# A change to a kernel

A Trainium2 kernel in Tile. Each change is traced through the code before it is run; then its result is given, and at the end why.

## The inputs

From the reference program:

~~~python
D_MODEL = 2048
BATCH = 1
SEQ = 512
DEPTH = 1
CHUNK = 64
QUERY_BLOCK = 128
D_MIX = D_MODEL
SB_WIDTH = D_MIX // 2
SB_HEADS = 8
SB_HEAD_DIM = SB_WIDTH // SB_HEADS
GLA_VALUE_WIDTH = D_MIX - SB_WIDTH
GLA_HEADS = 4
GLA_KEY_WIDTH = GLA_VALUE_WIDTH // 2
GLA_HEAD_K = GLA_KEY_WIDTH // GLA_HEADS
GLA_HEAD_V = GLA_VALUE_WIDTH // GLA_HEADS
GLA_GATE_RANK = 16
GLA_GATE_TAU = 16.0
NORM_EPS = 1e-6
SPLIT_SIZES = (SB_WIDTH, SB_WIDTH, SB_WIDTH, SB_WIDTH,
               GLA_KEY_WIDTH, GLA_KEY_WIDTH, GLA_VALUE_WIDTH,
               GLA_VALUE_WIDTH, GLA_GATE_RANK)
IN_WIDTH = sum(SPLIT_SIZES)
kernel_name = "hybrid_stickbreaking_gla_block"
_drawn_inputs = setup_inputs
def setup_inputs(seed: int = 0) -> dict:
    key = jax.random.key(seed)
    ks = jax.random.split(key, 11)
    f32 = jnp.float32
    x = jax.random.normal(ks[0], (BATCH, SEQ, D_MODEL), f32)
    norm_gain = 1.0 + 0.02 * jax.random.normal(ks[1], (DEPTH, D_MODEL), f32)
    w_in = jax.random.normal(ks[2], (DEPTH, D_MODEL, IN_WIDTH), f32) * D_MODEL ** -0.5
    sb_q_gain = 1.0 + 0.02 * jax.random.normal(ks[3], (DEPTH, SB_HEAD_DIM), f32)
    sb_k_gain = 1.0 + 0.02 * jax.random.normal(ks[4], (DEPTH, SB_HEAD_DIM), f32)
    sb_o_gain = 1.0 + 0.02 * jax.random.normal(ks[5], (DEPTH, SB_WIDTH), f32)
    gla_w_alpha = jax.random.normal(ks[6], (DEPTH, GLA_GATE_RANK, GLA_KEY_WIDTH), f32) * GLA_GATE_RANK ** -0.5
    gla_b_alpha = 0.1 * jax.random.normal(ks[7], (DEPTH, GLA_KEY_WIDTH), f32)
    gla_o_gain = 1.0 + 0.02 * jax.random.normal(ks[8], (DEPTH, GLA_VALUE_WIDTH), f32)
    w_out = jax.random.normal(ks[9], (DEPTH, D_MIX, D_MODEL), f32) * (0.5 * D_MIX ** -0.5)
    return {"x": x, "norm_gain": norm_gain, "w_in": w_in, "sb_q_gain": sb_q_gain,
            "sb_k_gain": sb_k_gain, "sb_o_gain": sb_o_gain, "gla_w_alpha": gla_w_alpha,
            "gla_b_alpha": gla_b_alpha, "gla_o_gain": gla_o_gain, "w_out": w_out}
def setup_inputs(seed=0):
    import zlib
    import numpy as np
    out = dict(_drawn_inputs(seed))
    spreads = {}
    factors = {'norm_gain': 5.157,
     'sb_q_gain': 8.0,
     'sb_k_gain': 8.0,
     'sb_o_gain': 8.0,
     'gla_b_alpha': 6.373,
     'gla_o_gain': 8.0}
    for name, (base, spread) in spreads.items():
        noise = np.random.default_rng([zlib.crc32(name.encode()), seed]).standard_normal(out[name].shape)
        drawn = base * np.exp(spread * noise) if base else spread * noise
        out[name] = __import__('jax').numpy.asarray(drawn.astype(out[name].dtype))
    for name, factor in factors.items():
        out[name] = (out[name] * factor).astype(out[name].dtype)
    return out
~~~

## The kernel

This version passes the check below. Lines that stand in the diff are not repeated here, as marked.

~~~python
from contextlib import ExitStack
import concourse.bass as bass
import concourse.tile as tile
from concourse import mybir
from concourse._compat import with_exitstack
F32 = mybir.dt.float32
F32R = mybir.dt.float32r
AF = mybir.ActivationFunctionType
ALU = mybir.AluOpType
PSUM = bass.MemoryType.PSUM
P = 128
S = 512
D = 2048
NK = D // P
NB = S // P
KU = 2
NU = NK // KU
NG_IN = 14
NG_OUT = 4
SBH = 8
GH = 4
RANK = 16
EPS = 1e-6
# ... lines 24 to 35 stand in the diff
    work = ctx.enter_context(tc.tile_pool(name="work", bufs=1))
    small = ctx.enter_context(tc.tile_pool(name="small", bufs=1))
# ... lines 38 to 49 stand in the diff
        return small.tile([P, n], F32, name=name, tag=f"sm{n}", bufs=16)
    def urgent():
        return tc.high_priority(offset=URGENT)
    turn = [0]
    def evac(dst, src, scale=None):
        turn[0] ^= 1
        if turn[0]:
            if scale is None:
                nc.scalar.copy(dst, src)
            else:
                nc.scalar.activation(dst, src, AF.Copy, scale=scale)
        elif scale is None:
            nc.vector.tensor_copy(dst, src)
        else:
            nc.vector.tensor_scalar(dst, src, scale, None, ALU.mult)
    def blocked(ap, n=NB):
        return ap.rearrange("p (b c) -> p b c", b=n)
    def spread(ap, n, c):
        return ap.rearrange("p (b o) -> p b o", o=1).broadcast_to([P, n, c])
    def weight_unit(src, tag):
        with urgent():
            st = wpool.tile([P, KU, S], F32, name=f"st_{tag}", tag="st", bufs=2)
            nc.sync.dma_start(st, src)
            hi = wpool.tile([P, KU, S], F32R, name=f"hi_{tag}", tag="hi", bufs=3)
            nc.scalar.copy(hi, st)
# ... lines 75 to 83 stand in the diff
                    k = u * KU + i
                    js = slice(j * P, (j + 1) * P)
                    first, last = k == 0, k == NK - 1
                    if tmajor:
                        terms = [(a_hi[k][:, js], hi[:, i, :]), (a_hi[k][:, js], lo[:, i, :]),
                                 (a_lo[k][:, js], hi[:, i, :])]
                    else:
# ... lines 91 to 124 stand in the diff
        nc.scalar.activation(y, y, AF.Exp, scale=-0.5)
        t = sm(f"t_{tag}", n)
        nc.vector.tensor_tensor(t, y, y, ALU.mult)
        nc.vector.scalar_tensor_tensor(t, t, -0.5, v, ALU.mult, ALU.mult)
        r = sm(f"r_{tag}", n)
        nc.vector.scalar_tensor_tensor(r, t, 1.5, y, ALU.add, ALU.mult)
        return r
    def rstd_of(ss, n, d, tag):
# ... lines 133 to 252 stand in the diff
                nc.vector.tensor_scalar(t, kvs[b], gm[h][:, b:b + 1], None, ALU.mult)
            else:
# ... lines 255 to 260 stand in the diff
            o = ptile(f"o{h}_{half}")
            for c in range(2):
# ... lines 263 to 271 stand in the diff
                b = half * 2 + c
# ... lines 273 to 299 stand in the diff
            with urgent():
                evac(t, acc[j])
            for h in range(4):
                junk = work.tile([P, P], F32, name=f"jq_{tag}{j}{h}", tag="junkq", bufs=1)
                nc.scalar.activation(junk, t[:, h * P:(h + 1) * P], AF.Square,
                                     accum_out=ss[:, j * 4 + h:j * 4 + h + 1])
            ns.append(t)
        v = sm(f"v_{tag}", 16)
        nc.vector.tensor_tensor(blocked(v), blocked(ss), spread(rstd2, NB, 4), ALU.mult)
        nc.vector.tensor_scalar(v, v, EPS, None, ALU.add)
        r = rsqrt(v, 16, tag)
# ... lines 311 to 325 stand in the diff
        nc.vector.tensor_tensor(lo, t, hi.bitcast(F32), ALU.subtract)
        return hi, lo, t
# ... lines 328 to 340 stand in the diff
        nc.scalar.activation(e, e, AF.Ln, bias=1.0)
        sp = e
        nc.vector.scalar_tensor_tensor(sp, ps, 0.0, e, ALU.max, ALU.add)
        for d in diag:
            ds = slice(d * P, (d + 1) * P)
            nc.gpsimd.affine_select(out=sp[:, ds], in_=sp[:, ds], compare_op=ALU.is_gt, fill=0.0,
                                    base=0, pattern=[[-1, P]], channel_multiplier=1)
        cs = wk(f"cs_{tag}")
        nc.vector.tensor_tensor_scan(cs[:, ::-1], rst[:, ::-1], sp[:, ::-1], 0.0, ALU.mult, ALU.add)
        nc.vector.tensor_tensor(cs, ps, cs, ALU.subtract)
        for d in diag:
            ds = slice(d * P, (d + 1) * P)
# ... lines 353 to 373 stand in the diff
            junk = work.tile([P, P], F32, name=f"ja{h}{tb}", tag="junkq", bufs=1)
# ... lines 375 to 413 stand in the diff
        for j in range(4):
            et = e0 + j
            z = wk(f"gz{et}")
            with urgent():
                nc.vector.tensor_tensor(z, acc[j], rbc, ALU.mult)
            e = wk(f"ge{et}")
            nc.scalar.activation(e, z, AF.Abs)
            nc.scalar.activation(e, e, AF.Exp, scale=-1.0)
            nc.scalar.activation(e, e, AF.Ln, bias=1.0)
# ... lines 423 to 445 stand in the diff
    t = w.reshape(NK, P, n, S)
    if order is not None:
        t = t[order]
    t = t.reshape(NU, KU, P, n, S).transpose(3, 0, 2, 1, 4)
    return np.ascontiguousarray(t)
def kernel(x, norm_gain, w_in, sb_q_gain, sb_k_gain, sb_o_gain, gla_w_alpha,
           gla_b_alpha, gla_o_gain, w_out):
    import numpy as np
    import concourse.bacc as bacc
    from concourse.bass_utils import run_bass_kernel_spmd
    a = np.asarray
    w = a(w_in)[0]
    rows = [a(norm_gain)[0].reshape(16, P), a(sb_q_gain)[0].reshape(1, P), a(sb_k_gain)[0].reshape(1, P),
            a(sb_o_gain)[0].reshape(8, P), a(gla_b_alpha)[0].reshape(4, P), a(gla_o_gain)[0].reshape(8, P)]
    arrays = {
        "x": np.ascontiguousarray(a(x)[0]),
        "xT": np.ascontiguousarray(a(x)[0].T),
        "w_in": _tiled(w[:, :NG_IN * S]),
        "w_lr": np.ascontiguousarray(w[:, NG_IN * S:].reshape(NK, P, RANK).transpose(1, 0, 2)),
        "w_alpha": np.ascontiguousarray(a(gla_w_alpha)[0]),
        "vecs": np.ascontiguousarray(np.concatenate(rows, 0).T),
        "w_out": _tiled(a(w_out)[0], list(range(8, 16)) + list(range(8))),
    }
    nc = bacc.Bacc("TRN2", target_bir_lowering=False, num_devices=1)
    args = [nc.dram_tensor(f"in_{k}", v.shape, mybir.dt.from_np(v.dtype), kind="ExternalInput").ap()
            for k, v in arrays.items()]
    o = nc.dram_tensor("out_0", (S, D), F32, kind="ExternalOutput").ap()
    with tile.TileContext(nc) as tc:
        body(tc, *args, o)
    r = run_bass_kernel_spmd(nc, [{f"in_{k}": v for k, v in arrays.items()}], core_ids=[0])
    return r.results[0]["out_0"].reshape(1, S, D)
~~~

## The check

Each version is built for the chip and then run in the instruction-level simulator with its race detector on. The run must end, and the outputs must be finite and agree with the reference within bounds. A version can fail by a data race, a semaphore race, a deadlock, NaN or inf, wrong values, a read of memory that it has not written, or a refusal by the build. The simulator fills memory that was never written with NaN and refuses most reads of bytes that still belong to an earlier tile. Tile gives a tile its slot at its first write; tiles of one tag take their slots in the order in which the code first writes them, while other ready work may be reordered; a deadlock over slots is found when the kernel is built.

## Change 1, to the kernel above

~~~diff
--- before.py
+++ after.py
@@ -24,12 +24,40 @@
 INV_TAU = 1.0 / 16.0
 HD_SCALE = float(P) ** -0.5
 V_NG, V_GQ, V_GK, V_GO, V_BA, V_GGO, NV = 0, 16, 17, 18, 26, 30, 38
-NWK, NRING = 10, 26
+NWK, NWT, NRING = 8, 6, 26
 URGENT = 1500
+LAT_W = 12.0
+class Sides:
+    def __init__(self):
+        self.t = 0.0
+        self.chains = []
+    def spawn(self, gen):
+        c = [gen, None, self.t]
+        self.chains.append(c)
+        self.advance(c)
+    def advance(self, c):
+        try:
+            y = next(c[0])
+        except StopIteration:
+            self.chains.remove(c)
+            return
+        c[1], c[2] = (y, self.t) if callable(y) else (None, self.t + y)
+    def step(self):
+        for c in self.chains:
+            if c[2] <= self.t and (c[1] is None or c[1]()):
+                self.advance(c)
+                return
+    def until(self, cond):
+        while not cond():
+            t = self.t
+            self.step()
+            if self.t == t:
+                self.t += 0.5
+    def idle(self):
+        return not self.chains
 @with_exitstack
 def body(ctx: ExitStack, tc: tile.TileContext, x, xT, w_in, w_lr, w_alpha, vecs, w_out, out):
     nc = tc.nc
-    nc.scalar.preload_act_table_set("natural_log_exp_and_others")
     const = ctx.enter_context(tc.tile_pool(name="const", bufs=1))
     hpool = ctx.enter_context(tc.tile_pool(name="hpool", bufs=1))
     wpool = ctx.enter_context(tc.tile_pool(name="wpool", bufs=1))
@@ -38,12 +66,29 @@
     ring = ctx.enter_context(tc.tile_pool(name="ring", bufs=1))
     pacc = ctx.enter_context(tc.tile_pool(name="pacc", bufs=4, space=PSUM))
     pside = ctx.enter_context(tc.tile_pool(name="pside", bufs=4, space=PSUM))
+    ctx.enter_context(tc.manual_schedule(engines={mybir.EngineType.PE}))
+    side = Sides()
+    def mm(o, l, r, **kw):
+        n = r.free_size()
+        slow = 4.0 if l.dtype == F32 or n < 256 else 1.0
+        side.t += n * slow * 0.422e-3
+        nc.tensor.matmul(o, l, r, **kw)
+    def transpose(o, i):
+        side.t += 0.109
+        nc.tensor.transpose(o, i, ident)
     def ptile(name):
         return pside.tile([P, S], F32, name=name, tag="side")
     def wk(name, dt=F32):
         return work.tile([P, S], dt, name=name, tag="wk", bufs=NWK)
+    held = [0]
     def rt(name, dt=F32):
+        held[0] += 1
+        assert held[0] <= NRING, name
         return ring.tile([P, S], dt, name=name, tag="ring", bufs=NRING)
+    def drop(n):
+        held[0] -= n
+    def room(n):
+        return lambda: held[0] + n <= NRING
     def spl(name):
         return work.tile([P, S], F32R, name=name, tag="spl", bufs=8)
     def sm(name, n):
@@ -75,9 +120,11 @@
             lo = wpool.tile([P, KU, S], F32R, name=f"lo_{tag}", tag="lo", bufs=3)
             nc.vector.tensor_tensor(lo, st, hi.bitcast(F32), ALU.subtract)
         return hi, lo
-    def product(src, a_hi, a_lo, tmajor, tag):
+    def product(src, a_hi, a_lo, tmajor, tag, before=None):
         acc = [pacc.tile([P, S], F32, name=f"acc_{tag}_{j}", tag="acc") for j in range(4)]
         for u in range(NU):
+            if before is not None:
+                before(u)
             hi, lo = weight_unit(src[u], f"{tag}_{u}")
             for j in range(4):
                 for i in range(KU):
@@ -91,34 +138,36 @@
                         terms = [(hi[:, i, js], a_hi[k]), (hi[:, i, js], a_lo[k]),
                                  (lo[:, i, js], a_hi[k])]
                     for n, (l, r) in enumerate(terms):
-                        nc.tensor.matmul(acc[j], l, r, start=first and n == 0, stop=last and n == 2)
+                        mm(acc[j], l, r, start=first and n == 0, stop=last and n == 2)
+                if u < NU - 1 or j == 3:
+                    side.step()
         return acc
+    with urgent():
+        nc.scalar.preload_act_table_set("natural_log_exp_and_others")
     vec = const.tile([P, NV], F32, name="vec")
-    nc.scalar.dma_start(vec, vecs)
     h_hi = [hpool.tile([P, S], F32R, name=f"h_hi{k}") for k in range(NK)]
     h_lo = [hpool.tile([P, S], F32R, name=f"h_lo{k}") for k in range(NK)]
-    with urgent():
-        for k in range(NK):
-            xk = rt(f"xk{k}")
-            nc.scalar.dma_start(xk, xT[k * P:(k + 1) * P, :])
-            g = vec[:, V_NG + k:V_NG + k + 1]
-            nc.scalar.activation(h_hi[k], xk, AF.Copy, scale=g)
-            nc.vector.scalar_tensor_tensor(h_lo[k], xk, g, h_hi[k].bitcast(F32), ALU.mult, ALU.subtract)
+    def load_h(u):
+        with urgent():
+            for k in range(u * KU, (u + 1) * KU):
+                xk = ring.tile([P, S], F32, name=f"xk{k}", tag="ring", bufs=NRING)
+                nc.sync.dma_start(xk, xT[k * P:(k + 1) * P, :])
+                if k == 0:
+                    nc.scalar.dma_start(vec, vecs)
+                g = vec[:, V_NG + k:V_NG + k + 1]
+                nc.scalar.activation(h_hi[k], xk, AF.Copy, scale=g)
+                nc.vector.scalar_tensor_tensor(h_lo[k], xk, g, h_hi[k].bitcast(F32), ALU.mult, ALU.subtract)
     ident = const.tile([P, P], F32, name="ident")
     nc.gpsimd.memset(ident, 1.0)
     nc.gpsimd.affine_select(out=ident, in_=ident, compare_op=ALU.is_equal, fill=0.0,
                             base=0, pattern=[[-1, P]], channel_multiplier=1)
-    ones = const.tile([P, S], F32, name="ones")
-    nc.gpsimd.memset(ones, 1.0)
-    blk = const.tile([P, S], F32, name="blk")
-    nc.gpsimd.memset(blk, 1.0)
-    nc.gpsimd.memset(blocked(blk)[:, :, 0:1], 0.0)
-    rstB = const.tile([P, S], F32, name="rstB")
-    nc.gpsimd.memset(rstB, 1.0)
-    nc.gpsimd.memset(rstB[:, 383:384], 0.0)
-    rstC = const.tile([P, S], F32, name="rstC")
-    nc.gpsimd.memset(rstC, 1.0)
-    nc.gpsimd.memset(rstC[:, 255:256], 0.0)
+    runs = const.tile([P, 2 * S], F32, name="runs")
+    nc.gpsimd.memset(runs, 1.0)
+    nc.gpsimd.memset(runs[:, S - 1:S], 0.0)
+    whole = runs[:, S:2 * S]
+    rstB = runs[:, P:P + S]
+    rstC = runs[:, 2 * P:2 * P + S]
+    ones = runs[:, S:S + P]
     def rsqrt(v, n, tag):
         y = sm(f"y_{tag}", n)
         nc.scalar.activation(y, v, AF.Ln)
@@ -133,120 +182,143 @@
         v = sm(f"v_{tag}", n)
         nc.vector.tensor_scalar(v, ss, 1.0 / d, EPS, ALU.mult, ALU.add)
         return rsqrt(v, n, tag)
-    ss16 = sm("ssx", 16)
-    for j in range(NB):
-        for i in range(4):
-            xt = rt(f"xt{j}_{i}")
-            nc.gpsimd.dma_start(xt, x[j * P:(j + 1) * P, i * S:(i + 1) * S])
-            nc.scalar.activation(xt, xt, AF.Square, accum_out=ss16[:, j * 4 + i:j * 4 + i + 1])
-    ss4 = sm("ssx4", NB)
-    nc.vector.tensor_reduce(ss4, blocked(ss16), mybir.AxisListType.X, ALU.add)
     rstd = const.tile([P, NB], F32, name="rstd")
-    nc.vector.tensor_copy(rstd, rstd_of(ss4, NB, D, "x"))
     rstd2 = const.tile([P, NB], F32, name="rstd2")
-    nc.vector.scalar_tensor_tensor(rstd2, rstd, 1.0 / P, rstd, ALU.mult, ALU.mult)
     rbc = const.tile([P, S], F32, name="rbc")
-    ps = ptile("rbc_ps")
-    for j in range(NB):
-        dg = work.tile([P, P], F32, name=f"dg{j}", tag="dg", bufs=2)
-        nc.vector.tensor_scalar(dg, ident, rstd[:, j:j + 1], None, ALU.mult)
-        nc.tensor.matmul(ps[:, j * P:(j + 1) * P], ones[:, 0:P], dg, start=True, stop=True)
-    nc.vector.tensor_copy(rbc, ps)
-    def by_token(src, tag):
-        acc = product(src, h_hi, h_lo, True, tag)
+    gqs = const.tile([P, 1], F32, name="gqs")
+    gk = vec[:, V_GK:V_GK + 1]
+    def x_norm():
+        ss16 = sm("ssx", 16)
+        for j in range(NB):
+            for i in range(4):
+                xt = wk(f"xt{j}_{i}")
+                nc.sync.dma_start(xt, x[j * P:(j + 1) * P, i * S:(i + 1) * S])
+                nc.scalar.activation(xt, xt, AF.Square, accum_out=ss16[:, j * 4 + i:j * 4 + i + 1])
+        ss4 = sm("ssx4", NB)
+        nc.vector.tensor_reduce(ss4, blocked(ss16), mybir.AxisListType.X, ALU.add)
+        nc.vector.tensor_copy(rstd, rstd_of(ss4, NB, D, "x"))
+        nc.vector.scalar_tensor_tensor(rstd2, rstd, 1.0 / P, rstd, ALU.mult, ALU.mult)
+        nc.vector.tensor_scalar(gqs, vec[:, V_GQ:V_GQ + 1], HD_SCALE, None, ALU.mult)
+        dgs = []
+        for j in range(NB):
+            dg = work.tile([P, P], F32, name=f"dg{j}", tag="dg", bufs=2)
+            nc.vector.tensor_scalar(dg, ident, rstd[:, j:j + 1], None, ALU.mult)
+            dgs.append(dg)
+            if j % 2:
+                yield 30.0 if j == 1 else 1.0
+                if j == 1:
+                    ps = ptile("rbc_ps")
+                for jj in (j - 1, j):
+                    mm(ps[:, jj * P:(jj + 1) * P], ones, dgs[jj], start=True, stop=True)
+        nc.vector.tensor_copy(rbc, ps)
+        done.add("rbc")
+    done = set()
+    qe, ke, gm = [], [], []
+    def decays():
+        lr_st = wk("lr_st")
+        nc.sync.dma_start(lr_st[:, 0:NK * RANK], w_lr)
+        wa = rt("wa")
+        nc.gpsimd.memset(wa, 0.0)
+        nc.sync.dma_start(wa[0:RANK, :], w_alpha)
+        nc.sync.dma_start(wa[RANK:2 * RANK, :], w_alpha)
+        blk = rt("blk")
+        nc.gpsimd.memset(blk, 1.0)
+        nc.gpsimd.memset(blocked(blk)[:, :, 0:1], 0.0)
+        lws = []
+        for q in range(4):
+            lw = spl(f"lr_w{q}")
+            nc.gpsimd.memset(lw.bitcast(F32), 0.0)
+            lw4 = blocked(lw)
+            src = lr_st[:, q * 4 * RANK:(q + 1) * 4 * RANK].rearrange("p (k r) -> p k r", k=4)
+            nc.scalar.copy(lw4[:, :, 0:RANK], src)
+            nc.vector.tensor_tensor(lw4[:, :, RANK:2 * RANK], src, lw4[:, :, 0:RANK].bitcast(F32), ALU.subtract)
+            lws.append(lw)
+        yield 40.0
+        yield lambda: "rbc" in done
+        ps = ptile("lr_ps")
+        for k in range(NK):
+            w = lws[k // 4][:, (k % 4) * P:(k % 4 + 1) * P]
+            mm(ps, w, h_hi[k], start=k == 0, stop=False)
+            mm(ps, w, h_lo[k], start=False, stop=k == NK - 1)
+            if k % 4 == 3 and k < NK - 1:
+                yield 0.0
+        lrT = wk("lrT")
+        nc.vector.tensor_tensor(lrT, ps, rbc, ALU.mult)
+        yield 2.5
+        for h in range(GH):
+            ps = ptile(f"lg{h}")
+            mm(ps, wa[:, h * P:(h + 1) * P], lrT, start=True, stop=True)
+            lg = wk(f"lgs{h}")
+            nc.scalar.activation(lg, ps, AF.Identity, bias=vec[:, V_BA + h:V_BA + h + 1])
+            e = wk(f"lge{h}")
+            nc.scalar.activation(e, lg, AF.Abs)
+            nc.scalar.activation(e, e, AF.Exp, scale=-1.0)
+            nc.scalar.activation(e, e, AF.Ln, bias=1.0)
+            nc.vector.scalar_tensor_tensor(lg, lg, 0.0, e, ALU.min, ALU.subtract)
+            cum = e
+            nc.vector.tensor_tensor_scan(cum, blk, lg, 0.0, ALU.mult, ALU.add)
+            mid = blocked(cum)[:, :, 63:64]
+            am = sm(f"amid{h}", NB)
+            nc.scalar.activation(am.rearrange("p (b o) -> p b o", o=1), mid, AF.Exp, scale=INV_TAU)
+            cp = lg
+            nc.vector.tensor_tensor(blocked(cp), blocked(cum), mid.broadcast_to([P, NB, P]), ALU.subtract)
+            qe_h, ke_h = rt(f"qe{h}"), rt(f"ke{h}")
+            nc.scalar.activation(qe_h, cp, AF.Exp, scale=INV_TAU)
+            nc.scalar.activation(ke_h, cp, AF.Exp, scale=-INV_TAU)
+            g = sm(f"gm{h}", 3)
+            nc.vector.tensor_tensor(g.rearrange("p (b o) -> p b o", o=1), blocked(qe_h)[:, 0:3, P - 1:P],
+                                    am[:, 1:4].rearrange("p (b o) -> p b o", o=1), ALU.mult)
+            nc.vector.scalar_tensor_tensor(qe_h, qe_h, HD_SCALE, rbc, ALU.mult, ALU.mult)
+            nc.vector.tensor_tensor(ke_h, ke_h, rbc, ALU.mult)
+            qe.append(qe_h), ke.append(ke_h), gm.append(g)
+            if h == GH - 1:
+                drop(2)
+            if h < GH - 1:
+                yield 3.0
+        done.add("decays")
+    def by_token(src, tag, before=None):
+        acc = product(src, h_hi, h_lo, True, tag, before)
         v = []
+        side.until(room(NB))
         for j in range(NB):
             t = rt(f"{tag}_{j}")
             with urgent():
                 evac(t, acc[j], rstd[:, j:j + 1])
             v.append(t)
         return v
-    gv = [by_token(w_in[10], "gv0")]
-    lr_st = wk("lr_st")
-    nc.scalar.dma_start(lr_st[:, 0:NK * RANK], w_lr)
-    wa = rt("wa")
-    nc.gpsimd.memset(wa, 0.0)
-    nc.scalar.dma_start(wa[0:RANK, :], w_alpha)
-    nc.scalar.dma_start(wa[RANK:2 * RANK, :], w_alpha)
-    ps = ptile("lr_ps")
-    for q in range(4):
-        lw = wk(f"lr_w{q}", F32R)
-        nc.gpsimd.memset(lw.bitcast(F32), 0.0)
-        lw4 = blocked(lw)
-        src = lr_st[:, q * 4 * RANK:(q + 1) * 4 * RANK].rearrange("p (k r) -> p k r", k=4)
-        nc.scalar.copy(lw4[:, :, 0:RANK], src)
-        nc.vector.tensor_tensor(lw4[:, :, RANK:2 * RANK], src, lw4[:, :, 0:RANK].bitcast(F32), ALU.subtract)
-        for i in range(4):
-            k = q * 4 + i
-            nc.tensor.matmul(ps, lw[:, i * P:(i + 1) * P], h_hi[k], start=k == 0, stop=False)
-            nc.tensor.matmul(ps, lw[:, i * P:(i + 1) * P], h_lo[k], start=False, stop=k == NK - 1)
-    lrT = wk("lrT")
-    nc.vector.tensor_tensor(lrT, ps, rbc, ALU.mult)
-    qe, ke, gm = [], [], []
-    for h in range(GH):
-        ps = ptile(f"lg{h}")
-        nc.tensor.matmul(ps, wa[:, h * P:(h + 1) * P], lrT, start=True, stop=True)
-        lg = wk(f"lgs{h}")
-        nc.scalar.activation(lg, ps, AF.Identity, bias=vec[:, V_BA + h:V_BA + h + 1])
-        e = wk(f"lge{h}")
-        nc.scalar.activation(e, lg, AF.Abs)
-        nc.scalar.activation(e, e, AF.Exp, scale=-1.0)
-        nc.scalar.activation(e, e, AF.Ln, bias=1.0)
-        nc.vector.scalar_tensor_tensor(lg, lg, 0.0, e, ALU.min, ALU.subtract)
-        cum = e
-        nc.vector.tensor_tensor_scan(cum, blk, lg, 0.0, ALU.mult, ALU.add)
-        mid = blocked(cum)[:, :, 63:64]
-        am = sm(f"amid{h}", NB)
-        nc.scalar.activation(am.rearrange("p (b o) -> p b o", o=1), mid, AF.Exp, scale=INV_TAU)
-        cp = lg
-        nc.vector.tensor_tensor(blocked(cp), blocked(cum), mid.broadcast_to([P, NB, P]), ALU.subtract)
-        qe_h, ke_h = rt(f"qe{h}"), rt(f"ke{h}")
-        nc.scalar.activation(qe_h, cp, AF.Exp, scale=INV_TAU)
-        nc.scalar.activation(ke_h, cp, AF.Exp, scale=-INV_TAU)
-        g = sm(f"gm{h}", 3)
-        nc.vector.tensor_tensor(g.rearrange("p (b o) -> p b o", o=1), blocked(qe_h)[:, 0:3, P - 1:P],
-                                am[:, 1:4].rearrange("p (b o) -> p b o", o=1), ALU.mult)
-        nc.vector.scalar_tensor_tensor(qe_h, qe_h, HD_SCALE, rbc, ALU.mult, ALU.mult)
-        nc.vector.tensor_tensor(ke_h, ke_h, rbc, ALU.mult)
-        qe.append(qe_h), ke.append(ke_h), gm.append(g)
-    gv.append(by_token(w_in[11], "gv1"))
-    onT = [None] * 16
     def decayed(src, f, tag):
         acc = product(src, h_hi, h_lo, False, tag)
         r = []
+        side.until(room(1))
         for h in range(GH):
             t = rt(f"{tag}d{h}")
             with urgent():
                 nc.vector.tensor_tensor(t, acc[h], f[h], ALU.mult)
+            drop(1)
             r.append(t)
         return r
-    ki = decayed(w_in[9], ke, "gk")
-    kin = []
-    for h in range(GH):
+    onT = [None] * 16
+    def gla_keys(h, kin):
+        yield 3.0
+        yield room(1)
         ps = ptile(f"kt{h}")
         for b in range(NB - 1):
             bs = slice(b * P, (b + 1) * P)
-            nc.tensor.transpose(ps[:, bs], ki[h][:, bs], ident)
+            transpose(ps[:, bs], ki[h][:, bs])
         t = rt(f"kin{h}")
         nc.vector.tensor_copy(t[:, :3 * P], ps[:, :3 * P])
-        kin.append(t)
-    qd = decayed(w_in[8], qe, "gq")
+        kin[h] = t
     def gla_head(h):
         v = gv[h // 2]
         vs = slice((h % 2) * 256, (h % 2) * 256 + 256)
-        ps = ptile(f"sc{h}")
-        for b in range(NB):
-            bs = slice(b * P, (b + 1) * P)
-            nc.tensor.matmul(ps[:, bs], ki[h][:, bs], qd[h][:, bs], start=True, stop=True)
-        sc = wk(f"scT{h}")
-        nc.scalar.copy(sc, ps)
-        nc.gpsimd.affine_select(out=blocked(sc), in_=blocked(sc), compare_op=ALU.is_ge, fill=0.0,
-                                base=0, pattern=[[0, NB], [1, P]], channel_multiplier=-1)
-        m = [None]
+        yield 3.0
+        yield lambda: h < 2 or onT[8 + 2 * (h - 2)] is not None
         kv0, kv1 = ptile(f"kv{h}_0"), ptile(f"kv{h}_1")
         kvs = [kv0[:, 0:256], kv0[:, 256:512], kv1[:, 0:256]]
         for b in range(3):
-            nc.tensor.matmul(kvs[b], kin[h][:, b * P:(b + 1) * P], v[b][:, vs], start=True, stop=True)
+            mm(kvs[b], kin[h][:, b * P:(b + 1) * P], v[b][:, vs], start=True, stop=True)
+        drop(1)
+        m = [None]
         for b in range(3):
             t = work.tile([P, 256], F32, name=f"m{h}_{b}", tag="mst", bufs=4)
             if b == 0:
@@ -255,6 +327,17 @@
                 nc.vector.tensor_tensor(t, kvs[b], m[b], ALU.add)
                 nc.vector.tensor_scalar(t, t, gm[h][:, b:b + 1], None, ALU.mult)
             m.append(t)
+        yield 0.0
+        ps = ptile(f"sc{h}")
+        for b in range(NB):
+            bs = slice(b * P, (b + 1) * P)
+            mm(ps[:, bs], ki[h][:, bs], qd[h][:, bs], start=True, stop=True)
+        drop(1)
+        sc = wk(f"scT{h}")
+        nc.scalar.copy(sc, ps)
+        nc.gpsimd.affine_select(out=blocked(sc), in_=blocked(sc), compare_op=ALU.is_ge, fill=0.0,
+                                base=0, pattern=[[0, NB], [1, P]], channel_multiplier=-1)
+        yield 6.0
         ss = sm(f"sso{h}", NB)
         on = []
         for half in range(2):
@@ -263,9 +346,9 @@
                 b = half * 2 + c
                 bs = slice(b * P, (b + 1) * P)
                 oc = o[:, c * 256:(c + 1) * 256]
-                nc.tensor.matmul(oc, sc[:, bs], v[b][:, vs], start=True, stop=b == 0)
+                mm(oc, sc[:, bs], v[b][:, vs], start=True, stop=b == 0)
                 if b > 0:
-                    nc.tensor.matmul(oc, qd[h][:, bs], m[b], start=False, stop=True)
+                    mm(oc, qd[h][:, bs], m[b], start=False, stop=True)
             t = wk(f"on{h}_{half}")
             evac(t, o)
             for c in range(2):
@@ -273,27 +356,28 @@
                 junk = work.tile([P, 256], F32, name=f"jo{h}_{b}", tag="junk", bufs=1)
                 nc.scalar.activation(junk, t[:, c * 256:(c + 1) * 256], AF.Square, accum_out=ss[:, b:b + 1])
             on.append(t)
+            if half == 0:
+                yield 0.0
+        drop(5 if h % 2 else 1)
         r = rstd_of(ss, NB, 256, f"o{h}")
         for half in range(2):
             nc.vector.tensor_tensor(blocked(on[half], 2), blocked(on[half], 2),
                                     spread(r[:, half * 2:half * 2 + 2], 2, 256), ALU.mult)
+        yield 10.0
+        yield room(2)
         for e in range(2):
             ps = ptile(f"ot{h}_{e}")
             for b in range(NB):
-                nc.tensor.transpose(ps[:, b * P:(b + 1) * P],
-                                    on[b // 2][:, (b % 2) * 256 + e * P:(b % 2) * 256 + (e + 1) * P], ident)
+                transpose(ps[:, b * P:(b + 1) * P],
+                          on[b // 2][:, (b % 2) * 256 + e * P:(b % 2) * 256 + (e + 1) * P])
             t = rt(f"gonT{h}_{e}")
             et = h * 2 + e
             evac(t, ps, vec[:, V_GGO + et:V_GGO + et + 1])
             onT[8 + et] = t
-    for h in range(GH):
-        gla_head(h)
-    gqs = const.tile([P, 1], F32, name="gqs")
-    nc.vector.tensor_scalar(gqs, vec[:, V_GQ:V_GQ + 1], HD_SCALE, None, ALU.mult)
-    gk = vec[:, V_GK:V_GK + 1]
-    def qk_normed(src, gain, tag):
+    def normed(src, gain, tag, ts):
         acc = product(src, h_hi, h_lo, True, tag)
         ns = []
+        side.until(room(NB))
         ss = sm(f"ss_{tag}", 16)
         for j in range(NB):
             t = rt(f"n_{tag}{j}")
@@ -311,15 +395,19 @@
         nc.vector.tensor_tensor(blocked(r), blocked(r), spread(rstd, NB, 4), ALU.mult)
         for j in range(NB):
             nc.vector.tensor_tensor(blocked(ns[j]), blocked(ns[j]), spread(r[:, j * 4:j * 4 + 4], 4, P), ALU.mult)
-        ts = []
-        for h in range(4):
-            ps = ptile(f"T_{tag}{h}")
-            for j in range(NB):
-                nc.tensor.transpose(ps[:, j * P:(j + 1) * P], ns[j][:, h * P:(h + 1) * P], ident)
-            t = rt(f"t_{tag}{h}")
-            evac(t, ps, gain)
-            ts.append(t)
-        return ts
+        def turned():
+            yield 16.0
+            for h in range(4):
+                yield room(1)
+                ps = ptile(f"T_{tag}{h}")
+                for j in range(NB):
+                    transpose(ps[:, j * P:(j + 1) * P], ns[j][:, h * P:(h + 1) * P])
+                t = rt(f"t_{tag}{h}")
+                evac(t, ps, gain)
+                ts.append(t)
+                yield 0.0
+            drop(4)
+        side.spawn(turned())
     def split(t, tag):
         hi, lo = spl(f"hi_{tag}"), spl(f"lo_{tag}")
         nc.vector.tensor_copy(hi, t)
@@ -328,13 +416,13 @@
     def scores(ps, q, k, tb):
         (qh, ql, qf), (kh, kl, kf) = q, k
         if tb == 0:
-            nc.tensor.matmul(ps, qf[:, 0:P], kf[:, 0:P], start=True, stop=True)
+            mm(ps, qf[:, 0:P], kf[:, 0:P], start=True, stop=True)
             return
         ts, n = slice(tb * P, (tb + 1) * P), (tb + 1) * P
-        nc.tensor.matmul(ps, qh[:, ts], kh[:, :n], start=True, stop=False)
-        nc.tensor.matmul(ps, qh[:, ts], kl[:, :n], start=False, stop=False)
-        nc.tensor.matmul(ps, ql[:, ts], kh[:, :n], start=False, stop=True)
-    def weights(ps, diag, rst, tag):
+        mm(ps, qh[:, ts], kh[:, :n], start=True, stop=False)
+        mm(ps, qh[:, ts], kl[:, :n], start=False, stop=False)
+        mm(ps, ql[:, ts], kh[:, :n], start=False, stop=True)
+    def weights(ps, diag, rst, tag, w):
         e = wk(f"e_{tag}")
         nc.scalar.activation(e, ps, AF.Abs)
         nc.scalar.activation(e, e, AF.Exp, scale=-1.0)
@@ -353,21 +441,67 @@
             nc.gpsimd.affine_select(out=cs[:, ds], in_=cs[:, ds], compare_op=ALU.is_gt, fill=-1e30,
                                     base=0, pattern=[[-1, P]], channel_multiplier=1)
         nc.scalar.activation(cs, cs, AF.Exp)
+        yield LAT_W
         pt = ptile(f"wT_{tag}")
         for b in range(4):
             bs = slice(b * P, (b + 1) * P)
-            nc.tensor.transpose(pt[:, bs], cs[:, bs], ident)
-        w = wk(f"w_{tag}")
+            transpose(pt[:, bs], cs[:, bs])
         evac(w, pt)
-        return w
-    def head_out(h, wts, v):
+    live = [0, 0]
+    def attention(g, qT, kT, v):
+        yield lambda: len(kT) == 4 and len(qT) == 4 and len(v) == 4
+        def bank(ps, diag, rst, tag, ready):
+            live[0] += 1
+            live[1] += 1
+            w = work.tile([P, S], F32, name=f"w_{tag}", tag="wT", bufs=NWT)
+            yield from weights(ps, diag, rst, tag, w)
+            live[0] -= 1
+            ready.append(w)
+        def blocks(w, lo, n):
+            return [w[:, (lo + i) * P:(lo + i + 1) * P] for i in range(n)]
+        def outs(h, n, c, ab):
+            yield lambda: len(c) == 1 and len(ab) == 2
+            yield 2.5
+            wts = [blocks(ab[1], 3, 1), blocks(c[0], 2 * n, 2), blocks(ab[1], 0, 3), blocks(ab[0], 0, 4)]
+            yield from head_out(h, wts, v, 2 + n)
+        free = lambda: live[0] < 3 and live[1] < NWT
+        for hp in range(2):
+            qk = []
+            for n in range(2):
+                h = 2 * hp + n
+                qk.append((split(qT[h], f"q{g}{h}"), split(kT[h], f"k{g}{h}")))
+            yield 4.0
+            yield free
+            ps = ptile(f"zC{g}{hp}")
+            for n in range(2):
+                scores(ps[:, n * 256:(n + 1) * 256], *qk[n], 1)
+            c = []
+            side.spawn(bank(ps, [1, 3], rstC, f"C{g}{hp}", c))
+            for n in range(2):
+                t = f"{g}{hp}{n}"
+                ab = []
+                yield free
+                ps = ptile(f"zA{t}")
+                scores(ps, *qk[n], 3)
+                side.spawn(bank(ps, [3], whole, f"A{t}", ab))
+                yield free
+                ps = ptile(f"zB{t}")
+                scores(ps[:, 0:384], *qk[n], 2)
+                scores(ps[:, 384:512], *qk[n], 0)
+                drop(2)
+                side.spawn(bank(ps, [2, 3], rstB, f"B{t}", ab))
+                side.spawn(outs(4 * g + 2 * hp + n, n, c, ab))
+    def head_out(h, wts, v, frees):
         hs = slice((h % 4) * P, (h % 4 + 1) * P)
         ps = ptile(f"a{h}")
         ss = sm(f"ssa{h}", 4)
         for tb in range(NB):
             ts = slice(tb * P, (tb + 1) * P)
             for sb in range(tb + 1):
-                nc.tensor.matmul(ps[:, ts], wts[tb][sb], v[sb][:, hs], start=sb == 0, stop=sb == tb)
+                mm(ps[:, ts], wts[tb][sb], v[sb][:, hs], start=sb == 0, stop=sb == tb)
+        live[1] -= frees
+        if h % 4 == 3:
+            drop(4)
         an = wk(f"an{h}")
         evac(an, ps)
         for tb in range(NB):
@@ -375,39 +509,32 @@
             nc.scalar.activation(junk, an[:, tb * P:(tb + 1) * P], AF.Square, accum_out=ss[:, tb:tb + 1])
         r = rstd_of(ss, 4, P, f"a{h}")
         nc.vector.tensor_tensor(blocked(an), blocked(an), spread(r, NB, P), ALU.mult)
+        yield 9.0
+        yield room(1)
         pt = ptile(f"aT{h}")
         for tb in range(NB):
             ts = slice(tb * P, (tb + 1) * P)
-            nc.tensor.transpose(pt[:, ts], an[:, ts], ident)
+            transpose(pt[:, ts], an[:, ts])
         t = rt(f"aonT{h}")
         evac(t, pt, vec[:, V_GO + h:V_GO + h + 1])
         onT[h] = t
-    def blocks(w, lo, n):
-        return [w[:, (lo + i) * P:(lo + i + 1) * P] for i in range(n)]
+    side.spawn(x_norm())
+    side.spawn(decays())
+    gv = [by_token(w_in[10], "gv0", load_h)]
+    gv.append(by_token(w_in[11], "gv1"))
+    ki = decayed(w_in[9], ke, "gk")
+    kin = [None] * GH
+    for h in range(GH):
+        side.spawn(gla_keys(h, kin))
+    qd = decayed(w_in[8], qe, "gq")
+    for h in range(GH):
+        side.spawn(gla_head(h))
     for g in range(2):
-        qT = qk_normed(w_in[0 + g], gqs, f"q{g}")
-        kT = qk_normed(w_in[2 + g], gk, f"k{g}")
-        v = by_token(w_in[4 + g], f"sv{g}")
-        for hp in range(2):
-            hh = (2 * hp, 2 * hp + 1)
-            wts = [[None] * 4, [None] * 4]
-            psc = ptile(f"zC{g}{hp}")
-            for n in range(2):
-                t = f"{g}{hp}{n}"
-                q, k = split(qT[hh[n]], f"q{t}"), split(kT[hh[n]], f"k{t}")
-                ps = ptile(f"zA{t}")
-                scores(ps, q, k, 3)
-                wts[n][3] = blocks(weights(ps, [3], ones, f"A{t}"), 0, 4)
-                ps = ptile(f"zB{t}")
-                scores(ps[:, 0:384], q, k, 2)
-                scores(ps[:, 384:512], q, k, 0)
-                w = weights(ps, [2, 3], rstB, f"B{t}")
-                wts[n][2], wts[n][0] = blocks(w, 0, 3), blocks(w, 3, 1)
-                scores(psc[:, n * 256:(n + 1) * 256], q, k, 1)
-            w = weights(psc, [1, 3], rstC, f"C{g}{hp}")
-            wts[0][1], wts[1][1] = blocks(w, 0, 2), blocks(w, 2, 2)
-            for n in range(2):
-                head_out(4 * g + 2 * hp + n, wts[n], v)
+        qT, kT, v = [], [], []
+        normed(w_in[0 + g], gqs, f"q{g}", qT)
+        normed(w_in[2 + g], gk, f"k{g}", kT)
+        side.spawn(attention(g, qT, kT, v))
+        v.extend(by_token(w_in[4 + g], f"sv{g}"))
     m_hi, m_lo = [None] * 16, [None] * 16
     for gi, e0 in ((12, 8), (13, 12), (6, 0), (7, 4)):
         acc = product(w_in[gi], h_hi, h_lo, False, f"g{gi}")
@@ -423,23 +550,31 @@
             nc.vector.scalar_tensor_tensor(e, z, 0.0, e, ALU.min, ALU.subtract)
             nc.scalar.activation(e, e, AF.Exp)
             nc.vector.tensor_tensor(e, z, e, ALU.mult)
+            assert onT[et] is not None, et
             nc.vector.tensor_tensor(e, e, onT[et], ALU.mult)
+            drop(1)
             hi = rt(f"mh{et}", F32R)
             lo = rt(f"ml{et}", F32R) if et >= 8 else spl(f"ml{et}")
             nc.scalar.copy(hi, e)
             nc.vector.tensor_tensor(lo, e, hi.bitcast(F32), ALU.subtract)
             m_hi[et], m_lo[et] = hi, lo
+    assert side.idle()
     order = [8, 9, 10, 11, 12, 13, 14, 15, 0, 1, 2, 3, 4, 5, 6, 7]
     mh, ml = [m_hi[i] for i in order], [m_lo[i] for i in order]
     for g in range(NG_OUT):
         cs = slice(g * S, (g + 1) * S)
-        acc = product(w_out[g], mh, ml, True, f"o{g}")
+        xr = []
+        def residual(u):
+            if 2 <= u < 2 + NB:
+                j = u - 2
+                t = wk(f"xr{g}_{j}")
+                tc.keep_in_program_order(nc.sync.dma_start(t, x[j * P:(j + 1) * P, cs]))
+                xr.append(t)
+        acc = product(w_out[g], mh, ml, True, f"o{g}", residual)
         for j in range(NB):
-            xr = wk(f"xr{g}_{j}")
-            nc.scalar.dma_start(xr, x[j * P:(j + 1) * P, cs])
             with urgent():
-                nc.vector.tensor_tensor(xr, acc[j], xr, ALU.add)
-            nc.sync.dma_start(out[j * P:(j + 1) * P, cs], xr)
+                nc.vector.tensor_tensor(xr[j], acc[j], xr[j], ALU.add)
+            nc.scalar.dma_start(out[j * P:(j + 1) * P, cs], xr[j])
 def _tiled(w, order=None):
     import numpy as np
     n = w.shape[1] // S
~~~

### Trace

1. Inventory of the diff, in order.
   - Constants: `NWK` goes 10→8 and `NWT=6` is new. Class `Sides` is added, a trace-time list of generators with a clock `t`. The table preload moves down into `urgent()`.
   - PE gets `manual_schedule`. `mm` and `transpose` wrap the PE calls. `held`, `drop` and `room` count ring tiles.
   - `product` gains `before(u)` and `side.step()`.
   - The load of `vec` and of the `xk` tiles moves into `load_h(u)`. `ones`, `rstB` and `rstC` become views of `runs`, with `blk` in the ring.
   - The x norm, decay, GLA key, GLA head, q/k transpose and attention parts become generators. `w` gets tag `wT`.
   - The gates gain asserts and `drop(1)`. The residual loads move into `residual(u)`, and the output DMA moves to the scalar queue.

2. Space, since `work` grows. Bytes per partition:
   - hpool: 32·2048 = 65536.
   - wpool: 8192+12288+12288 = 32768.
   - work: wk 16384, wT 12288, spl 16384, dg 1024, mst 4096, junk 1024, junkq 512, giving 51712.
   - ring: 26·2048 = 53248.
   - const, padded to 32 bytes: vec 160, ident 512, runs 4096, rstd 32, rstd2 32, rbc 2048, gqs 32, giving 6912.
   - small: sm16 1024, sm4 512, sm3 512, giving 2048.

   The sum is 212224. The Trainium skill's SBUF page leaves about 208 KiB = 212992 after the descriptor scratch. It fits with several hundred bytes to spare. PSUM is 4+4 banks, unchanged.

3. Views of `runs`. The zero is at column 511. `rstB = runs[:, 128:640]` has it at 383, and `rstC = runs[:, 256:768]` at 255, the old positions. `whole` and `ones` start at 512 and hold only 1.0. Both memsets are emitted before any spawn. Values agree.

4. Who writes the bytes that the first side chain reads? The order at the end of `body` is `side.spawn(x_norm())`, `side.spawn(decays())`, then `gv = [by_token(w_in[10], "gv0", load_h)]`. `spawn` calls `self.advance(c)`, which calls `next(c[0])` at once, so `x_norm` is traced up to its first `yield`.
   - The 16 `xt` tiles are written by `nc.sync.dma_start(xt, ...)` before their Square. Good.
   - `rstd` and `rstd2` are written, then read. Good.
   - Next comes `nc.vector.tensor_scalar(gqs, vec[:, V_GQ:V_GQ + 1], HD_SCALE, None, ALU.mult)`, which reads column 16 of `vec`.
   - `dg0` and `dg1` read `ident`, memset and selected earlier. Good. Then comes `yield 30.0`, at j = 1.

   The `gqs` line therefore lies in the first segment, before any yield.

5. Where is `vec` written? The old line `nc.scalar.dma_start(vec, vecs)` after the allocation is deleted. The only remaining write is `if k == 0: nc.scalar.dma_start(vec, vecs)` inside `load_h`. That function is only passed as `before`, and runs in `product` at `before(u)` with u = 0. `product` for gv0 is first entered after both spawns. Could a `side.step()` delay the `gqs` read past it? No: the read is made inside `spawn` itself, not in a later step. Could the scheduler move the read behind the DMA? The dependency is recorded in trace order: the read comes first with no writer, and the DMA becomes a later write over a read. No read-after-write edge exists, so the read takes place on a tile that has no slot or holds only fill. This is a certain fault.

6. Consequence if it got further. `gqs` is the gain for `turned` of q0 and q1 (`evac(t, ps, gain)`), so NaN would reach every query and then the outputs. The earlier event is the read of unwritten memory itself. The other `vec` readers: `load_h` takes `g` after the DMA, the bias in `decays` comes after `yield 40.0`, the `V_GGO` and `V_GO` gains in `gla_head` and `head_out` come in chains spawned after the gv0 product, and `gk` is only a view. Only `gqs` is early.

7. dg, 2 slots: `dg0` and `dg1` have their matmuls emitted before `dg2` is written, after the 30.0 yield. `rbc_ps` stays live over one yield, in one of four banks. Closed.

8. Ring. After the spawns `held` is 2 (`wa`, `blk`). The 16 uncounted `xk` make 18 of 26, and each is last read inside `load_h`. gv0 then adds 4, and `decays` adds 8 and drops 2. gv1 brings `held` to 16, ki adds 4 and drops 4 of `ke`, and the four `kin` make 20. `qd` keeps that level. Each `drop` stands after the last emitted use, so program order is a feasible order. No slot cycle is seen there.

9. spl, 8 slots. `decays` holds 4 until the lr matmuls. Each head pair in `attention` holds exactly 8, and the next pair is split only after the pair's last `scores` is emitted. The eight `ml0..7` come at the gi = 6 and 7 gates, two products (about 83 units of `t`) after attention 1 becomes ready. Its ten banks, three at a time with 12.0 each, take about 40 units. Closed.

10. wT and the order of `ab`. `live[1] < NWT` bounds the banks at 6. Chain A is spawned before B with the same delay and stands earlier in the list, so `ab[0]` is A. Heads free 2 and 3, five per pair. The z banks are read fully before `LAT_W`, so `side` holds no PSUM tile there.

11. Residual: xr j is loaded at u = 2..5 and read after the product. The output DMA reads the same tile after the add, through a tracked dependency. Closed.

12. Weighing. The `gqs` read of `vec` stands ahead of the tile's only write on every schedule, and nothing found elsewhere precedes it. The forecast is a read of memory never written, met when `vec[:, 16:17]` is read for `gqs`. NaN would only be its sequel.

Verdict before the run: it reads memory that it has not written, or goes out of bounds (chance of passing: 4 in 100).

### Result

The version read memory that it had not written, or went out of bounds.

~~~text
RuntimeError: Attempt to read data for sbuf tensor vec_82 (id: 6) accessed memory that's uninitialized
~~~

## Trying a fix

Steps 4 and 5 of the trace found this fault. The `vec_82` in the message is the tile `vec`, whose column 16 feeds `gqs` during `side.spawn(x_norm())`, ahead of its only DMA. The repair defers that read past the yields and leaves the new load order intact.

~~~diff
--- before.py
+++ after.py
@@ -199,5 +199,4 @@
         nc.vector.tensor_copy(rstd, rstd_of(ss4, NB, D, "x"))
         nc.vector.scalar_tensor_tensor(rstd2, rstd, 1.0 / P, rstd, ALU.mult, ALU.mult)
-        nc.vector.tensor_scalar(gqs, vec[:, V_GQ:V_GQ + 1], HD_SCALE, None, ALU.mult)
         dgs = []
         for j in range(NB):
@@ -212,4 +211,5 @@
                     mm(ps[:, jj * P:(jj + 1) * P], ones, dgs[jj], start=True, stop=True)
         nc.vector.tensor_copy(rbc, ps)
+        nc.vector.tensor_scalar(gqs, vec[:, V_GQ:V_GQ + 1], HD_SCALE, None, ALU.mult)
         done.add("rbc")
     done = set()
~~~

The chain resumes only after `t` reaches 30.0, during the gv0 product and so after `load_h(0)` has issued the DMA of `vec`. The read is now a tracked dependency, and `gqs` is still written long before `turned` uses it. No tile, slot or count changes. The failing version was already built and running, so slot deadlocks are unlikely; a race or a wrong value hidden behind the first fault is the remaining risk. Chance of passing: 90 in 100.

The patched version passed the check.

The run confirms that tracing the `gqs` line behind the DMA of `vec` ends the fault; the patched version was not run on a chip. The patch cures it, since `gqs` now waits for the DMA. It gives up no part of the change: only the point at which `gqs` is computed moves, to the end of `x_norm`, still ahead of its use in `turned`. Another place to mend is the load, put back directly after the allocation of `vec`.

## Why change 1 failed

The deciding rule is one of trace order: a tile's write must be traced before its read. Dependencies are recorded as the code is traced, so a read with no earlier writer gets nothing to wait for, and the later DMA can only be ordered after it. Before the change, the DMA stood directly after the allocation, ahead of every reader.

A chip would be harmed: `gqs` would be computed from whatever the bytes held and used as the query gain.

The trace in hindsight. The forecast was right, by the real cause. Steps 4 and 5 decided it, and they hold.

Step 9 is false where it says "two products (about 83 units of `t`)". The first of `ml0..7` is written after the products for gi = 12, 13 and 6, so three products lie between. At 192 matmuls of 0.216 each, a product is about 41.5, so the distance is about 124. The closure stands with more margin.

The space sum, 212224 against about 208 KiB, recounts correctly. Beyond the build, the first result settles the `vec` read only. The patched version keeps the ring, `spl` and `wT` code as the change wrote it, and it passed the check.

To carry over. When straight-line code becomes generators that are advanced at spawn and a load moves into a callback, list what each generator reads before its first `yield` and check that the write of those bytes is traced before the read, either before the spawn or earlier in the generator itself.
